# Transformer layers: sparse, differential and forgetting attention, convolution mixer, gated FFNs

A Trainium2 kernel in Tile, and a series of changes to it. Each change is traced through the code, then its result is given.

The kernel keeps activations channel-major as [128, 512] chunks and splits most fp32 matmul operands into a rounded high part and a residual, so `mm3` forms a product from three matmuls. The PE runs in code order under `manual_schedule`. `Weave` and `pipeline` interleave independent projection work with the attention units, whose `apply` generators are advanced step by step. Big activations live in twelve slots of tag `B`, weights in `whp` and `wxp`, and PSUM is shared by five `b` banks and three `s` banks. In the convolution layer the 31 taps of a chunk are divided between the PE, a ScalarE/GpSimd sum and VectorE, and a layer norm computed by halves of the tokens feeds the last projection; Tile orders all of this from the order of reads and writes in the code.

## The inputs

The reference program's inputs, by name, type and shape:

~~~text
x: float32 [1, 512, 1024]
attn_pre_norm: float32 [1, 1024]
w_in: float32 [1, 1024, 2840]
lambda_q1: float32 [1, 64]
lambda_k1: float32 [1, 64]
lambda_q2: float32 [1, 64]
lambda_k2: float32 [1, 64]
diff_subln: float32 [1, 128]
k_cmp_pos: float32 [1, 32, 64]
k_cmp_w1: float32 [1, 2048, 256]
k_cmp_w2: float32 [1, 256, 64]
v_cmp_pos: float32 [1, 32, 64]
v_cmp_w1: float32 [1, 2048, 256]
v_cmp_w2: float32 [1, 256, 64]
w_out: float32 [1, 1024, 1024]
attn_post_norm: float32 [1, 1024]
ffn_pre_norm: float32 [1, 1024]
w_gate: float32 [1, 1024, 2816]
w_up: float32 [1, 1024, 2816]
w_down: float32 [1, 2816, 1024]
ffn_post_norm: float32 [1, 1024]
norm_mix_pre_2: float32 [2, 1024]
norm_mix_post_2: float32 [2, 1024]
norm_ffn_pre_2: float32 [2, 1024]
norm_ffn_post_2: float32 [2, 1024]
w_in_2: float32 [1, 1024, 3080]
b_forget_2: float32 [1, 8]
w_short_conv_2: float32 [1, 3, 512]
w_out_2: float32 [1, 1024, 1024]
w_pw1_2: float32 [1, 1024, 2048]
b_pw1_2: float32 [1, 2048]
w_dw_2: float32 [1, 31, 1024]
b_dw_2: float32 [1, 1024]
ln_g_2: float32 [1, 1024]
ln_b_2: float32 [1, 1024]
w_pw2_2: float32 [1, 1024, 1024]
b_pw2_2: float32 [1, 1024]
w_ffn_in_2: float32 [2, 1024, 5632]
w_ffn_out_2: float32 [2, 2816, 1024]
~~~

## The kernel

This version passes the check below. Parts that the changes do not touch are left out, as marked.

~~~python
from contextlib import ExitStack
from itertools import chain
import numpy as np
import concourse.bass as bass
import concourse.tile as tile
from concourse import mybir
from concourse._compat import with_exitstack
F32 = mybir.dt.float32
F32R = mybir.dt.float32r
BF16 = mybir.dt.bfloat16
AF = mybir.ActivationFunctionType
ALU = mybir.AluOpType
AX = mybir.AxisListType.X
MUL, ADD, SUB = ALU.mult, ALU.add, ALU.subtract
P = 128
S = 512
D = 1024
KC = D // P
DFF = 2816
NH = DFF // P
THIRDS = ((0, 8), (8, 8), (16, 6))
EPS = 1e-6
LN_EPS = 1e-5
NEG = -1e30
NC = 31
TAPS = 31
DQ, DK, DV, NQ, CK, CV, SK, SV, WK, WV, GT = (
    0, 512, 1024, 1536, 2048, 2176, 2304, 2432, 2560, 2688, 2816)
GB2, GC2, XA2, Q2, K2, V2, F2 = 0, 512, 1024, 1536, 2048, 2560, 3072
def _unit_list():
# ... lines 31 to 43 left out
    u += [("p2", c) for c in range(8)]
    return {k: i for i, k in enumerate(u)}
UNITS = _unit_list()
COLS = {}
def _col(name, n):
    COLS[name] = (sum(w for _, w in COLS.values()), n)
for _n in ("attn_pre", "attn_post", "ffn_pre", "ffn_post", "mix_pre0", "mix_post0", "ffn_pre0",
           "ffn_post0", "mix_pre1", "mix_post1", "ffn_pre1", "ffn_post1", "b_dw", "ln_g", "ln_b", "b_pw2"):
    _col(_n, 8)
_col("b_pw1", 16)
_col("w_dw", 8 * TAPS)
_col("w_short", 12)
_col("subln", 1)
# ... lines 57 to 59 left out
NCOLS = sum(w for _, w in COLS.values())
CONST = {}
for _n, _w in (("causal", 128), ("tri", 128), ("bm", 4), ("rowok", 16), ("cmpmask", 512),
               ("cos", 512), ("sin", 512)):
    CONST[_n] = (sum(w for _, w in CONST.values()), _w)
NCONST = sum(w for _, w in CONST.values())
NPT1 = 1
L1_WANT = (0.5,) * 17 + (0.9,)
L2_WANT = (2.5,)
TURN = 1
KD = 15
NPE = (7,) * 5 + (16, 16, 12)
NPOOL = (11,) * 5 + (8, 8, 8)
NSUM = 6
NLATE = 5
CB = 9
NDIAG = max(NPE)
@with_exitstack
def kernel_body(ctx: ExitStack, tc: tile.TileContext, xT, cols_d, const_d, cw2_d, wts, outT):
    nc = tc.nc
    from concourse.masks import make_identity
    ctx.enter_context(tc.manual_schedule(engines={mybir.EngineType.PE}))
    constp = ctx.enter_context(tc.tile_pool(name="const", bufs=1))
    blkp = ctx.enter_context(tc.tile_pool(name="blk", bufs=12))
    rawp = ctx.enter_context(tc.tile_pool(name="raw", bufs=3))
    whp = ctx.enter_context(tc.tile_pool(name="wh", bufs=3))
    tmpp = ctx.enter_context(tc.tile_pool(name="tmp", bufs=7))
    smp = ctx.enter_context(tc.tile_pool(name="sm", bufs=8))
    statp = ctx.enter_context(tc.tile_pool(name="stat", bufs=2))
    accp = ctx.enter_context(tc.tile_pool(name="accp", bufs=1))
    dramp = ctx.enter_context(tc.tile_pool(name="dram", bufs=1, space=bass.MemoryType.DRAM))
    psum = ctx.enter_context(tc.tile_pool(name="psb", bufs=5, space=bass.MemoryType.PSUM))
    psum_s = ctx.enter_context(tc.tile_pool(name="pss", bufs=3, space=bass.MemoryType.PSUM))
    def blk(dt=F32):
        return blkp.tile([P, 4, S], dt, name="B", tag="B")
    def tmp(dt=F32):
        return tmpp.tile([P, S], dt, name="t", tag="t")
    def small(n=16):
        return smp.tile([P, n], F32, name="sm", tag="sm%d" % n)
    def bank(tag="b"):
        return psum.tile([P, S], F32, name=tag, tag="b")
    def sbank():
        return psum_s.tile([P, S], F32, name="s", tag="s")
    FULL = slice(0, S)
    HALF = (slice(0, S // 2), slice(S // 2, S))
    cols = constp.tile([P, NCOLS], F32, name="cols")
    gain0 = constp.tile([P, 8], F32, name="gain0")
    nc.sync.dma_start(out=gain0, in_=cols_d[:, 0:8])
    ident = constp.tile([P, P], F32, name="ident")
    make_identity(nc, ident)
    identb = constp.tile([P, P], BF16, name="identb")
    nc.gpsimd.tensor_copy(identb, ident)
    ones = constp.tile([P, P], F32, name="ones")
    nc.gpsimd.memset(ones, 1.0)
    mhalf = constp.tile([P, 4], F32, name="mhalf")
    nc.gpsimd.memset(mhalf, -0.5)
    maskn = constp.tile([P, P], BF16, name="maskn")
    maskp = constp.tile([P, P], BF16, name="maskp")
    tri = constp.tile([P, P], F32, name="tri")
    def col(name, i=0, n=1):
        o = COLS[name][0] + i
        return cols[:, o:o + n]
    wpools = [whp]
    wcount = [0]
    def wload(key, n=1024, lo=None, pool=None):
        raw = rawp.tile([P, 1024], F32, name="raw", tag="raw")
        nc.sync.dma_start(out=raw[:, :n], in_=wts[UNITS[key], :, :n])
        if pool is None:
            pool = wpools[wcount[0] % len(wpools)]
            wcount[0] += 1
        if pool is blkp:
            t = blk(F32R).rearrange("p c t -> p (c t)")
            hi, lw = t[:, 0:1024], t[:, 1024:2048]
        else:
            hi = pool.tile([P, 1024], F32R, name="whi", tag="whi")
            lw = pool.tile([P, 1024], F32R, name="wlo", tag="wlo")
        nc.scalar.activation(hi[:, :n], raw[:, :n], AF.Copy)
        (lo or nc.vector).tensor_tensor(lw[:, :n], raw[:, :n], hi[:, :n].bitcast(F32), op=SUB)
        return hi, lw
    def mm3(out, terms, start=True, stop=True):
        n = len(terms)
        for k, (ah, al, bh, bl) in enumerate(terms):
            nc.tensor.matmul(out, al, bh, start=start and k == 0, stop=False)
            nc.tensor.matmul(out, ah, bl, start=False, stop=False)
            nc.tensor.matmul(out, ah, bh, start=False, stop=stop and k == n - 1)
    class Act:
        def __init__(self, nch=8):
            self.h = [blk(F32R) for _ in range((nch + 3) // 4)]
            self.l = [blk(F32R) for _ in range((nch + 3) // 4)]
        def hi(self, c, ts=FULL):
            return self.h[c // 4][:, c % 4, ts]
        def lo(self, c, ts=FULL):
            return self.l[c // 4][:, c % 4, ts]
        def put(self, c, src, scale=None, ts=FULL):
            hi, lo = self.hi(c, ts), self.lo(c, ts)
            if scale is None:
                nc.scalar.activation(hi, src, AF.Copy)
                nc.vector.tensor_tensor(lo, src, hi.bitcast(F32), op=SUB)
            else:
                nc.scalar.activation(hi, src, AF.Copy, scale=scale)
                nc.vector.scalar_tensor_tensor(lo, src, scale, hi.bitcast(F32), op0=MUL, op1=SUB)
    def unit_mm(ps, w, act, k0, nk, woff=0, start=True, stop=True, ts=FULL):
        hi, lo = w
        mm3(ps, [(hi[:, woff + j * P:woff + (j + 1) * P], lo[:, woff + j * P:woff + (j + 1) * P],
                  act.hi(k0 + j, ts), act.lo(k0 + j, ts)) for j in range(nk)], start, stop)
    def unit_gen(ps, w, act, nk=KC, k0=0, woff=0, step=1, ts=FULL):
        for j in range(0, nk, step):
            n = min(step, nk - j)
            unit_mm(ps, w, act, k0 + j, n, woff + j * P, j == 0, j + n == nk, ts)
            yield 0.65 * n * (ts.stop - ts.start) / S
    def token_gen(ps, act, i, wv, step, n):
        for k in range(0, KC, 2):
            token_mm(ps, act, i, wv, step, n, (k, k + 1))
            yield 0.65 * n / 256
    def run(gen):
        for _ in gen:
            pass
    class Weave:
        def __init__(self, fill):
            self.fill = fill
            self.credit = 0.0
            self.over = False
        def want(self, t):
            self.credit += t
            while self.credit > 0 and not self.over:
                c = next(self.fill, None)
                if c is None:
                    self.over = True
                else:
                    self.credit -= c
        def until(self, cond):
            while not cond() and not self.over:
                c = next(self.fill, None)
                if c is None:
                    self.over = True
                else:
                    self.credit -= c
    class Start:
        def __init__(self, keys, pools):
            self.w = [wload(k, pool=p) for k, p in zip(keys, pools)]
            self.ps = None
        def step(self, act, k, ts):
            if self.ps is None:
                self.ps = [bank("mm") if n < 3 else sbank() for n in range(len(self.w))]
            for w, ps in zip(self.w, self.ps):
                o = slice(k * P, (k + 1) * P)
                mm3(ps[:, ts], [(w[0][:, o], w[1][:, o], act.hi(k, ts), act.lo(k, ts))], k == 0, k == KC - 1)
    class Stat:
        def __init__(self):
            self.acc = accp.tile([P, S], F32, name="acc", tag="acc")
            self.n = {}
            self.extra = [[], []]
        def add(self, src, ts=FULL, last=False):
            key = ts.start, ts.stop
            if last:
                t = tmp()
                nc.scalar.activation(t[:, ts], src, AF.Square)
                for h in range(2):
                    if ts == FULL or ts == HALF[h]:
                        self.extra[h].append(t)
            elif not self.n.get("any") and not self.n.get(key):
                nc.scalar.activation(self.acc[:, ts], src, AF.Square)
            else:
                t = tmp()
                nc.scalar.activation(t[:, ts], src, AF.Square)
                nc.gpsimd.tensor_tensor(self.acc[:, ts], self.acc[:, ts], t[:, ts], op=ADD)
            self.n[key] = 1
            if ts == FULL:
                self.n["any"] = 1
    def colsum(srcs, tiles=range(4)):
        ps = sbank()
        for i in tiles:
            for k, s in enumerate(srcs):
                nc.tensor.matmul(ps[:, i:i + 1], s[:, i * P:(i + 1) * P], ones[:, 0:1],
                                 start=k == 0, stop=k == len(srcs) - 1)
        return ps
    def bcast(src, tiles=range(4)):
        ps = sbank()
        for i in tiles:
            nc.tensor.transpose(ps[:, i * P:(i + 1) * P], src[:, i:i + 1].to_broadcast([P, P]), ident)
        return ps
    class Rstd:
        def __init__(self, stat):
            self.stat = stat
            self.rc = statp.tile([P, 4], F32, name="rc", tag="rc")
            self.R = statp.tile([P, S], F32, name="R", tag="R")
        def one(self, h):
            t = slice(2 * h, 2 * h + 2)
            ps = colsum([self.stat.acc] + self.stat.extra[h], range(2 * h, 2 * h + 2))
            ms = small(4)
            nc.vector.tensor_scalar(ms[:, t], ps[:, t], 1.0 / D, EPS, op0=MUL, op1=ADD)
            nc.gpsimd.tensor_tensor(self.rc[:, t], ms[:, t], mhalf[:, t], op=ALU.pow)
        def two(self, h):
            pr = bcast(self.rc, range(2 * h, 2 * h + 2))
            nc.scalar.activation(self.R[:, HALF[h]], pr[:, HALF[h]], AF.Copy)
        def within(self, gen, n1, n2):
            n = 0
            for _ in gen:
# ... lines 258 to 261 left out
                if n == n2:
                    self.two(0)
                    self.two(1)
    def transition(tail, fst, f, xs, gpost, gpre, start_keys, start_pools, pre_keys, start=None):
        if gpre and start is None:
            start = Start(start_keys, start_pools)
        act = Act() if gpre else None
        st = Stat() if gpre else None
        rs = Rstd(fst)
        def post(c, h):
            ts = HALF[h]
            x = xs[c // 4][:, c % 4, ts]
            t = tmp()
            nc.vector.scalar_tensor_tensor(t[:, ts], f[c // 4][:, c % 4, ts], col(gpost, c), rs.R[:, ts],
                                           op0=MUL, op1=MUL)
            (nc.gpsimd if c % 2 else nc.vector).tensor_tensor(x, x, t[:, ts], op=ADD)
            if gpre:
                act.put(c, x, scale=col(gpre, c), ts=ts)
                st.add(x, ts)
            else:
                nc.sync.dma_start(out=outT[c * P:(c + 1) * P, ts], in_=x)
        def go(c, h):
            if gpre:
                start.step(act, c, HALF[h])
        for t in tail:
            run(t(0))
        rest = Weave(chain(*[t(1) for t in tail]))
        rest.want(1.3)
        rs.one(0)
        rest.want(2.1)
        rs.two(0)
        post(0, 0)
        post(1, 0)
        rest.want(100)
        go(0, 0)
        post(2, 0)
        rs.one(1)
        go(1, 0)
        post(3, 0)
        go(2, 0)
        rs.two(1)
        go(3, 0)
        for c in range(4, 8):
            post(c, 0)
            go(c, 0)
        for c in range(8):
            post(c, 1)
            go(c, 1)
            if gpre and c in (1, 3) and pre_keys:
                key, n = pre_keys.pop(0)
                pre[key] = wload(key, n, pool=whp)
        return start, act, st
    pre = {}
    def out_first(key, kh, act, f, lo=None):
        for mp in range(4):
            w = wload((key, kh, mp), lo=lo)
            for mi in range(2):
                m = mp * 2 + mi
                ps = bank("mm")
                yield from unit_gen(ps, w, act, 4, 0, mi * 512)
                nc.scalar.activation(f[m // 4][:, m % 4, :], ps, AF.Copy)
    def out_second(key, kh, act, f, xs, gpost, gpre, start_keys, start_pools, pre_keys, last=iter(())):
        fst = Stat()
        tail = []
        ws = [wload((key, kh, mp), pool=whp) for mp in range(2)]
        ps = [bank("mm") for _ in range(4)]
        for k in range(4):
            if k == 3:
                run(last)
            for m in range(4):
                unit_mm(ps[m], ws[m // 2], act, k, 1, (m % 2) * 512 + k * P, k == 0, k == 3)
                if k < 3 and m in (0, 2):
                    next(last, None)
        def add(ps, m, ts):
            fm = f[m // 4][:, m % 4, ts]
            nc.vector.tensor_tensor(fm, ps[:, ts], fm, op=ADD)
            fst.add(fm, ts, last=m == 7)
        for m in range(4):
            add(ps[m], m, FULL)
        for mp in (2, 3):
            w = wload((key, kh, mp), pool=whp)
            for mi in range(2):
                def unit(ts, m=mp * 2 + mi, mi=mi, w=w):
                    ps = bank("mm")
                    yield from unit_gen(ps[:, ts], w, act, 4, 0, mi * 512, ts=ts)
                    add(ps, m, ts)
                tail.append(lambda h, unit=unit: unit(HALF[h]))
        return transition(tail, fst, f, xs, gpost, gpre, start_keys, start_pools, pre_keys)
    dscr = dramp.tile([8, 2, P, NDIAG * P], F32, name="dscr")
    def diag_jobs(pool):
        wsp = pool.tile([P, 2, 8 * TAPS], F32R, name="wsp")
        wd = col("w_dw", 0, 8 * TAPS)
        nc.scalar.activation(wsp[:, 0, :], wd, AF.Copy)
        nc.vector.tensor_tensor(wsp[:, 1, :], wd, wsp[:, 0, :].bitcast(F32), op=SUB)
        for c in range(KC):
            for i in range(2):
                for q in range(0, NPE[c], 4):
                    n = min(4, NPE[c] - q)
                    t = tmp()
                    nc.gpsimd.tensor_tensor(
                        t[:, :n * P].rearrange("p (k m) -> p k m", k=n), ident.unsqueeze(1).to_broadcast([P, n, P]),
                        wsp[:, i, c * TAPS + q:c * TAPS + q + n].bitcast(F32).unsqueeze(2).to_broadcast([P, n, P]),
                        op=MUL)
                    nc.sync.dma_start(out=dscr[c, i, :, q * P:(q + n) * P], in_=t[:, :n * P])
                    yield
    def ffn(l, xs, start, act, st, gpost, gpre, start_keys, start_pools, pre_keys=None, extra=None):
        rs = Rstd(st)
        R = rs.R
        wys = ExitStack()
        wyp = wys.enter_context(tc.tile_pool(name="wy", bufs=1))
# ... lines 372 to 427 left out
    class PT:
        def __init__(self, pool, i):
            self.h = pool.tile([P, 1408], F32R, name="pth%d" % i)
            self.l = pool.tile([P, 1408], F32R, name="ptl%d" % i)
            for t in (self.h, self.l):
                nc.gpsimd.memset(t[:, 0:P].bitcast(F32), 0.0)
        AV = ((0, 640, 512, 0), (1, 256, 384, 128), (2, 1152, 256, 256), (3, 0, 256, 256))
        def fill(self, p):
            def piece(parts, off):
                ps = bank("pt")
                for n, (i, kb) in enumerate(parts):
                    nc.tensor.transpose(ps[:, n * P:(n + 1) * P], p[i][:, kb * P:(kb + 1) * P], ident)
                n = len(parts) * P
                nc.scalar.activation(self.h[:, off:off + n], ps[:, :n], AF.Copy)
                nc.vector.tensor_tensor(self.l[:, off:off + n], ps[:, :n], self.h[:, off:off + n].bitcast(F32), op=SUB)
# ... lines 443 to 445 left out
        def av(self, out, passes, start, stop):
            n = 0
            for kb, off, w, q0 in self.AV:
                for lhs, which in passes:
# ... lines 450 to 452 left out
                    n += 1
    def scores(q, k1, k2, i, mask):
        n = (i + 1) * P
        w = max(256, n)
# ... lines 457 to 462 left out
    def rows(ppool):
        p = ppool.tile([P, 1280], F32, name="p", tag="p")
        return [p[:, o:o + n] for o, n in ((0, 128), (128, 256), (384, 384), (768, 512))]
    def softmax_rows(ppool, q, k1, k2):
        nm, sm = small(4), small(4)
        ps_ = rows(ppool)
        for i in range(4):
            s, n = scores(q, k1, k2, i, maskn)
            nc.vector.tensor_reduce(nm[:, i:i + 1], s[:, :n], axis=AX, op=ALU.max, negate=True)
            nc.scalar.activation(ps_[i], s[:, :n], AF.Exp, bias=nm[:, i:i + 1], accum_out=sm[:, i:i + 1])
        return ps_, sm
    def fold_halves(av, dst):
        t = tmp()
        nc.scalar.activation(t[0:64], av[64:128], AF.Copy)
        nc.vector.tensor_tensor(dst, av[0:64], t[0:64], op=ADD)
    def token_mm(ps, act, i, wv, step, n, ks=range(KC)):
        mm3(ps, [(act.hi(k)[:, i * P:(i + 1) * P], act.lo(k)[:, i * P:(i + 1) * P],
                  wv[k // step][0][:, (k % step) * n:(k % step) * n + n],
                  wv[k // step][1][:, (k % step) * n:(k % step) * n + n]) for k in ks],
            ks[0] == 0, ks[-1] == KC - 1)
    def pipeline(units, fil, want, hooks={}):
        prev, tail = None, iter(())
        for k, u in enumerate(units + [None]):
            w = want[min(k, len(want) - 1)]
            if k in hooks:
                hooks[k]()
            for i in range(4):
                if u:
                    u.score(i)
                adv(tail)
                fil(k).want(w)
                if prev and i == TURN:
                    prev.turn()
            run(tail)
            if prev:
                tail = iter(prev.apply())
                adv(tail)
                fil(k).want(w)
            prev = u
        return tail
    def adv(gen, n=1):
        for _ in range(n):
            next(gen, None)
    with ExitStack() as es:
        l1 = es.enter_context(tc.tile_pool(name="l1", bufs=1))
        xs0 = [blk() for i in range(2)]
        cR = l1.tile([P, S], F32, name="cR")
        sR = l1.tile([P, S], F32, name="sR")
        con = blk().rearrange("p c t -> p (c t)")[:, 0:788]
        bm = l1.tile([P, 4], F32, name="bm")
        rowok = l1.tile([P, 16], F32, name="rowok")
        cmpb = l1.tile([P, S], BF16, name="cmpb")
        def xload(c):
            nc.sync.dma_start(out=xs0[c // 4][:, c % 4, :], in_=xT[c * P:(c + 1) * P, :])
        xload(0)
        w0 = wload(("in1", "ksA"))
        xload(1)
        w1 = wload(("in1", "ksB"))
        for c in range(2, KC):
            xload(c)
        act = Act()
        st = Stat()
        start = Start((), ())
        start.w = [w0, w1]
# ... lines 527 to 542 left out
        def cst(name):
            o, n = CONST[name]
            return con[:, o:o + n]
# ... lines 546 to 550 left out
        nc.gpsimd.tensor_copy(rowok, cst("rowok"))
        def proj(key, lo=None):
            w = wload(key, lo=lo)
            ps = bank("mm")
            unit_mm(ps, w, act, 0, KC)
            return ps
        def rope_gen(name, q, lo=None):
            ws = [wload(("in1", name + n), lo=lo) for n in "AB"]
            ps = []
            for w in ws:
                ps.append(bank("mm"))
                yield from unit_gen(ps[-1], w, act)
            scr[name] = rope_pair(name, q, ps)
        scr = {}
        def rope_pair(name, q, AB):
            A, B = AB
# ... lines 567 to 577 left out
            d = dramp.tile([4, P, S], F32, name="scr_" + name)
# ... lines 579 to 581 left out
        def load_rows(d, order):
            t = blk(F32R)
            for n, i in enumerate(order):
                nc.sync.dma_start(out=t[32 * n:32 * n + 32].bitcast(F32),
                                  in_=d[i].rearrange("(m r) t -> r m t", m=4))
            return t
        def load_q(d):
            return load_rows(d, (0, 1, 2, 3))
        def load_k(d):
            return load_rows(d, (0, 1, 2, 3)), load_rows(d, (2, 3, 0, 1))
        VC = [l1.tile([P, 4, P], F32R, name="vc%d" % g) for g in range(2)]
        PC = [[l1.tile([P, S], F32R, name="pc%d%d" % (g, i)) for i in range(2)] for g in range(2)]
        gates = l1.tile([P, 4, 24], F32, name="gates")
        nlam = l1.tile([P, 1], F32, name="nlam")
        sub8 = l1.tile([P, 1], F32, name="sub8")
        ptp = es.enter_context(tc.tile_pool(name="pt1", bufs=1))
        pp = es.enter_context(tc.tile_pool(name="p1", bufs=2))
        PTs = [PT(ptp, i) for i in range(NPT1)]
        npt = [0]
        def next_pt():
            npt[0] += 1
            return PTs[npt[0] % len(PTs)]
        KA, KB = load_k(rope_pair("ks", False, start.ps[0:2]))
        Q = [load_q(rope_pair("nq0", True, pq))]
        VV = blk(F32R)
# ... lines 607 to 621 left out
        cp = cpp.enter_context(tc.tile_pool(name="cmp", bufs=1))
# ... lines 623 to 643 left out
        cw2 = cp.tile([P, 2, 2, 64], F32, name="cw2")
# ... lines 645 to 659 left out
        def compress(s):
# ... lines 661 to 668 left out
            for w4 in range(4):
                raw = rawp.tile([P, 1024], F32, name="raw", tag="raw")
# ... lines 671 to 687 left out
            hT = cp.tile([P, 2, 62], F32, name="hT%d" % s)
# ... lines 689 to 709 left out
            else:
                for g in range(2):
                    rep = cp.tile([P, 2, P], F32, name="rep%d" % g)
# ... lines 713 to 719 left out
                    vt = cp.tile([P, P], F32R, name="vt%d" % g)
# ... lines 721 to 762 left out
        def dv_gen(c):
            if not dvt:
                dvt.extend((blk(F32R), blkx.tile([P, 4, S], F32R, name="dvl")))
# ... lines 766 to 798 left out
        blkx = es.enter_context(tc.tile_pool(name="blkx", bufs=1))
# ... lines 800 to 805 left out
            def __init__(self, g, hh, src):
                self.g, self.hh, self.src = g, hh, src
# ... lines 808 to 823 left out
            def turn(self):
                self.pt = next_pt()
                self.pt.fill(self.p)
# ... lines 827 to 844 left out
        def load_d(i):
            qk[i] = (load_q(scr["dq%d" % i]),) + load_k(scr["dk%d" % i])
        class DiffUnit:
            def __init__(self, hd):
                self.hd = hd
# ... lines 850 to 870 left out
            def turn(self):
                self.pt = next_pt()
                self.pt.fill(self.p)
            def apply(self):
# ... lines 875 to 883 left out
                ms = small(4)
                nc.vector.tensor_tensor(ms, f0, f0, op=MUL)
                nc.vector.scalar_tensor_tensor(ms, cs[:, 0:4], 1.0 / P, ms, op0=MUL, op1=MUL)
                nc.vector.tensor_scalar(ms, ms, EPS, None, op0=ADD)
                w = small(4)
                nc.gpsimd.tensor_tensor(w, ms, mhalf, op=ALU.pow)
                nc.vector.tensor_tensor(w, w, f0, op=MUL)
                yield
                pr = bcast(w)
                rd = tmp()
                nc.scalar.activation(rd, pr, AF.Copy)
                o = tmp()
                nc.vector.scalar_tensor_tensor(o, av, sub8, rd, op0=MUL, op1=MUL)
                mixd.put(hd, o)
        def out_gen():
            f1.extend(blk() for _ in range(2))
            yield from out_first("wo1", 1, mixn, f1, lo=gp)
        units = [NsaUnit(g, hh, src) for g in range(2) for hh in range(4) for src in range(2)]
        units += [DiffUnit(hd) for hd in range(4)]
        fills = [Weave(chain(rope_gen("dq1", True, gp), rope_gen("dk1", False, gp), dv_gen(0), dv_gen(1))),
                 Weave(iter(())), Weave(out_gen())]
        def load_first():
            fills[0].want(100)
            load_d(0)
        last = pipeline(units, lambda k: fills[0 if k < KD else 1 if k < 17 else 2], L1_WANT,
                 {KD: load_first, 17: lambda: load_d(1)})
        for _ in range(2):
            fills[2].want(1.3)
            adv(last)
        fills[2].want(100)
        f = f1
    wxp = ctx.enter_context(tc.tile_pool(name="wx", bufs=3))
    starts = (wxp, wxp, wxp, whp)
    wpools.append(wxp)
    def reload_x(src):
        xs = [blk() for _ in range(2)]
        for i in range(2):
            nc.sync.dma_start(out=xs[i], in_=src[i * 512:(i + 1) * 512, :].rearrange("(c p) t -> p c t", p=P))
        return xs
    def ffn_keys(l):
        return [(n, l, j) for j in range(2) for n in ("fg", "fu")]
    def ffn_pre(l):
        return [((n, l, 2), 1024) for n in ("fg", "fu")]
    xs = reload_x(xT)
    start, act, st = out_second("wo1", 0, mixd, f, xs, "attn_post", "ffn_pre", ffn_keys(0), starts, ffn_pre(0), last)
    with tc.tile_pool(name="wsp", bufs=1) as wsp:
        start, act, st = ffn(0, xs, start, act, st, "ffn_post", "mix_pre0",
                             [("in2", n, c) for c in range(2) for n in ("q", "k")], starts,
                             [(("vf", 0), 792), (("vf", 1), 792)], wsp)
    with ExitStack() as es:
        xd = dramp.tile([D, S], F32, name="xd")
        for i in range(2):
            nc.sync.dma_start(out=xd[i * 512:(i + 1) * 512, :].rearrange("(c p) t -> p c t", p=P), in_=xs[i])
        l2 = es.enter_context(tc.tile_pool(name="l2", bufs=1))
        ptp = es.enter_context(tc.tile_pool(name="pt2", bufs=1))
        pp = es.enter_context(tc.tile_pool(name="p2", bufs=2))
        rs = Rstd(st)
        rc, R = rs.rc, rs.R
        def proj2(key, lo=None):
            w = wload(key, lo=lo)
            ps = bank("mm")
            yield from unit_gen(ps, w, act)
            return ps
        fl = l2.tile([P, 4, 8], F32, name="fl")
        def v_gen(wv, n, step):
            V = blk(F32R)
# ... lines 950 to 962 left out
        def split2(c, ps, sc, dsts):
            t = tmp()
            nc.vector.tensor_tensor(t, ps, R, op=MUL)
            H, L = tmp(F32R), tmp(F32R)
# ... lines 967 to 973 left out
        QF, KF = [blk(F32R)], [(blk(F32R), blk(F32R))]
        vg = v_gen([pre.pop(("vf", i), None) or wload(("vf", i), n, pool=whp) for i, n in enumerate((792, 792, 528))],
                   264, 3)
        def pieces():
            for k, t in enumerate(vg):
                yield t
                if k == 7:
                    for c in range(2):
                        split2(c, start.ps[2 * c], -0.125, QF)
                        split2(c, start.ps[2 * c + 1], 1.0, KF[0])
# ... lines 984 to 991 left out
        lf = l2.tile([P, 32], F32, name="lf")
# ... lines 993 to 1006 left out
        def conv_chunk(c):
            up = l2.tile([P, S + 2], F32, name="up")
# ... lines 1009 to 1027 left out
        def filler2():
            for c in (2, 3):
                yield from qk_more(c)
            wv = [wload(("v2", i), pool=whp, lo=gp) for i in range(2)]
            yield from v_gen(wv, 256, 4)
            for c in range(4):
                yield from conv_chunk(c)
        class FoxUnit:
            def __init__(self, h):
                self.h = h
# ... lines 1038 to 1057 left out
            def turn(self):
                self.pt = PTs[0]
                self.pt.fill(self.p)
# ... lines 1061 to 1075 left out
        def out2():
            f.extend(blk() for _ in range(2))
            yield from out_first("wo2", 0, mixa[0], f)
# ... lines 1079 to 1085 left out
        cc = l2.tile([P, 4, 8], F32, name="cc")
        ncc = l2.tile([P, 4, 8], F32, name="ncc")
# ... lines 1088 to 1097 left out
    with ExitStack() as es:
        l3 = es.enter_context(tc.tile_pool(name="l3", bufs=1))
        gtp = es.enter_context(tc.tile_pool(name="gt", bufs=3))
        ytp = es.enter_context(tc.tile_pool(name="yt", bufs=3))
        sqp = es.enter_context(tc.tile_pool(name="sq", bufs=2))
        rs = Rstd(st)
        R = rs.R
        cv = [blk() for _ in range(2)]
        PAD = TAPS - 1
        mu = l3.tile([P, S], F32, name="mu")
        rstd = l3.tile([P, S], F32, name="rstd")
        nshift = l3.tile([P, S], F32R, name="nshift")
        identr = l3.tile([P, P], F32R, name="identr")
        nc.scalar.activation(identr, ident, AF.Copy)
        s1 = l3.tile([P, S], F32, name="s1")
# ... lines 1113 to 1123 left out
        def gate(c):
# ... lines 1125 to 1127 left out
            uh, ul = u2[:, 0:PAD + S], u2[:, 544:544 + PAD + S]
            nc.gpsimd.memset(up[:, 0:PAD], 0.0)
            zg, ta = [gtp.tile([P, S], F32, name="g", tag="g") for _ in range(2)]
            nc.vector.tensor_tensor(zg, pg, R, op=MUL)
            nc.scalar.activation(zg, zg, AF.Sigmoid, bias=col("b_pw1", 8 + c))
            nc.vector.tensor_tensor(ta, pa, R, op=MUL)
            yield
            nc.vector.scalar_tensor_tensor(up[:, PAD:], ta, col("b_pw1", c), zg, op0=ADD, op1=MUL)
            nc.scalar.activation(uh, up, AF.Copy)
            yield
            nc.vector.tensor_tensor(ul, up, uh.bitcast(F32), op=SUB)
            gated[c] = up, uh, ul
        def diag_load(c):
            res = []
            for q in range(0, NPE[c], 8):
                n = min(8, NPE[c] - q)
                pool = wpools[wcount[0] % len(wpools)] if c < 5 else whp
                wcount[0] += 1
                d2 = [pool.tile([P, 1024], F32R, name="d" + t, tag=t) for t in ("whi", "wlo")]
                for i in range(2):
                    nc.sync.dma_start(out=d2[i][:, :n * P].bitcast(F32), in_=dscr[c, i, :, q * P:(q + n) * P])
                res += [(k, d2[0][:, (k - q) * P:(k - q + 1) * P], d2[1][:, (k - q) * P:(k - q + 1) * P])
                        for k in range(q, q + n)]
            return res
        def pe_taps(c, pcv, diag, uh, ul, ts=FULL, part=slice(None)):
            last = diag[part][-1][0] == NPE[c] - 1
            t0, t1 = ts.start, ts.stop
            mm3(pcv[:, ts], [(dh, dl, uh[:, k + t0:k + t1], ul[:, k + t0:k + t1]) for k, dh, dl in diag[part]],
                diag[part][0][0] == 0, last and c < 2)
            if last and c >= 2:
                nc.tensor.matmul(pcv[:, ts], identr, nshift[:, ts], start=False, stop=True)
        def long_conv(c, pcv, up, ts=FULL):
            tap = lambda k: col("w_dw", c * TAPS + k)
            x = lambda k: up[:, k + ts.start:k + ts.stop]
            k1 = NPE[c]
            k0 = k1 + NPOOL[c]
            y2 = ytp.tile([P, S], F32, name="y", tag="y")[:, ts]
            nc.scalar.activation(y2, x(k1), AF.Identity, scale=tap(k1), bias=col("b_dw", c))
            for k in range(k1 + 1, k0):
                t = tmp()[:, ts]
                nc.scalar.activation(t, x(k), AF.Copy, scale=tap(k))
                nc.gpsimd.tensor_tensor(y2, y2, t, op=ADD)
            yield
            y = cv[c // 4][:, c % 4, ts]
            z = scr[:, c % 2, ts]
            late = c == 0 or c >= NLATE
            for n, k in enumerate(range(k0, TAPS)):
                o = y if n % 2 else z
                if n == 0 or n == 1 and late:
                    nc.vector.tensor_scalar(o, x(k), tap(k), None, op0=MUL)
                else:
                    nc.vector.scalar_tensor_tensor(o, x(k), tap(k), pcv[:, ts] if n == 1 else o, op0=MUL, op1=ADD)
                yield
            nc.vector.tensor_tensor(y, y, z, op=ADD)
            yield
            if late:
                nc.vector.tensor_tensor(y, y, pcv[:, ts], op=ADD)
                yield
            nc.vector.tensor_tensor(y, y, y2, op=ADD)
        def sums(c, d):
            if c == 0:
                nc.scalar.activation(s2, d, AF.Square)
                nc.gpsimd.tensor_copy(s1, d)
                return
            t = sqp.tile([P, S], F32, name="q", tag="q")
            nc.scalar.activation(t, d, AF.Square)
            if c < NSUM:
                nc.gpsimd.tensor_tensor(s1, s1, d, op=ADD)
                nc.gpsimd.tensor_tensor(s2, s2, t, op=ADD)
                if c == NSUM - 1:
                    pend.append((s1, s2))
            else:
                pend.append((d, t))
# ... lines 1201 to 1209 left out
        for c in range(KC - 1):
# ... lines 1211 to 1224 left out
            adv(nxt)
            adv(conv, 2)
            if c + 4 < KC:
                pre["p1g", c + 4] = wload(("p1g", c + 4))
            elif c == 6:
                start.w.append(wload(("p2", 3), pool=whp))
            adv(nxt)
            if c == 1:
                pm = bank("mm")
                nc.tensor.matmul(pm, ones, ds[0], start=True, stop=True)
                nc.scalar.activation(nshift, pm, AF.Copy, scale=-1.0 / P)
            if c in (1, 2):
                nc.vector.tensor_tensor(ds[c - 1], ds[c - 1], nshift.bitcast(F32), op=ADD)
            if c:
                sums(c - 1, ds[c - 1])
            if c + 3 < KC:
                run(pair(c + 3))
            run(conv)
        c = KC - 1
        up, uh, ul = gated[c]
        pcv = sbank()
        diag = diag_load(c)
        sums(c - 1, ds[c - 1])
        first, late = pend[:1], pend[1:]
        psd = [bank("mm") for _ in range(2)]
        for h, ts in enumerate(HALF):
            nc.tensor.matmul(psd[h][:, ts], ones, first[0][0][:, ts], start=True, stop=False)
        early = small(8)
        pa = colsum([first[0][0]])
        nc.vector.tensor_scalar(early[:, 0:4], pa[:, 0:4], 1.0 / D, None, op0=MUL)
        pb = colsum([first[0][1]])
        nc.vector.tensor_scalar(early[:, 4:8], pb[:, 0:4], 1.0 / D, LN_EPS, op0=MUL, op1=ADD)
        q = sqp.tile([P, S], F32, name="q", tag="q")
        late.append((ds[c], q))
        m1, ms, rc = small(4), small(4), small(4)
        def square(h):
            nc.scalar.activation(q[:, HALF[h]], ds[KC - 1][:, HALF[h]], AF.Square)
        def stats(h):
            ts, t = HALF[h], slice(2 * h, 2 * h + 2)
            e = slice(4 + 2 * h, 6 + 2 * h)
            tiles = range(2 * h, 2 * h + 2)
            pa = colsum([d for d, _ in late], tiles)
            for k, (d, _) in enumerate(late):
                nc.tensor.matmul(psd[h][:, ts], ones, d[:, ts], start=False, stop=k == len(late) - 1)
            pb = colsum([t for _, t in late], tiles)
            nc.scalar.activation(mu[:, ts], psd[h][:, ts], AF.Copy, scale=1.0 / D)
            yield
            nc.vector.scalar_tensor_tensor(m1[:, t], pa[:, t], 1.0 / D, early[:, t], op0=MUL, op1=ADD)
            nc.vector.tensor_tensor(m1[:, t], m1[:, t], m1[:, t], op=MUL)
            nc.vector.tensor_tensor(m1[:, t], early[:, e], m1[:, t], op=SUB)
            nc.vector.scalar_tensor_tensor(ms[:, t], pb[:, t], 1.0 / D, m1[:, t], op0=MUL, op1=ADD)
            nc.gpsimd.tensor_tensor(rc[:, t], ms[:, t], mhalf[:, t], op=ALU.pow)
            yield
            pr = bcast(rc, tiles)
            nc.scalar.activation(rstd[:, ts], pr[:, ts], AF.Copy)
        pe_taps(c, pcv, diag, uh, ul, HALF[0])
        pe_taps(c, pcv, diag, uh, ul, HALF[1])
        run(long_conv(c, pcv, up, HALF[0]))
        square(0)
        nc.scalar.activation(ytp.tile([P, S], F32, name="y", tag="y")[:, 0:4], mhalf, AF.Silu)
        st0, st1 = stats(0), stats(1)
        conv = long_conv(c, pcv, up, HALF[1])
        adv(st0)
        adv(conv, CB)
        adv(st0)
        run(conv)
        run(st0)
        vact = Act()
        items = [(c, ts) for ts in HALF for c in range(KC)]
        n = len(items)
        def part(i):
            return ds[items[i][0]][:, items[i][1]]
        def centre(i):
            if i < n:
                nc.vector.tensor_tensor(part(i), part(i), mu[:, items[i][1]], op=SUB)
        def scale(i):
            if i < n:
                nc.vector.tensor_tensor(part(i), part(i), rstd[:, items[i][1]], op=MUL)
        def silu(i):
            if i < n:
                c = items[i][0]
                nc.scalar.activation(part(i), part(i), AF.Silu, scale=col("ln_g", c), bias=col("ln_b", c))
        with tc.manual_schedule(engines={mybir.EngineType.Activation}):
            for i in range(2):
                centre(i)
                scale(i)
            silu(0)
            square(1)
            for i, (c, ts) in enumerate(items):
                nc.scalar.activation(vact.hi(c, ts), part(i), AF.Copy)
                centre(i + 2)
                scale(i + 2)
                silu(i + 1)
                nc.vector.tensor_tensor(vact.lo(c, ts), part(i), vact.hi(c, ts).bitcast(F32), op=SUB)
                start.step(vact, c, ts)
                if i in (2, 4, 5):
                    adv(st1)
        f = [blk() for _ in range(2)]
        fst = Stat()
        tail = []
        for m in range(KC):
            w = None if m < 4 else wload(("p2", m), pool=whp if m > 4 else None)
            def pw2(ts, m=m, w=w):
                if m < 4:
                    ps = start.ps[m]
                else:
                    ps = bank("mm")
                    yield from unit_gen(ps[:, ts], w, vact, ts=ts)
                fm = f[m // 4][:, m % 4, ts]
                nc.scalar.activation(fm, ps[:, ts], AF.Identity, bias=col("b_pw2", m))
                fst.add(fm, ts, last=m == 7)
            if m < 5:
                run(pw2(FULL))
            else:
                tail.append(lambda h, pw2=pw2: pw2(HALF[h]))
    start, act, st = transition(tail, fst, f, xs, "mix_post1", "ffn_pre1", ffn_keys(2), starts, ffn_pre(2))
    ffn(2, xs, start, act, st, "ffn_post1", None, None, None)
def _chunk(W, k0, nk, cols):
    w = W[k0 * P:(k0 + nk) * P][:, cols]
    return w.reshape(nk, P, -1).transpose(1, 0, 2).reshape(P, -1)
def _pack_weights(a):
    out = np.zeros((len(UNITS), P, 1024), np.float32)
    def put(key, w):
        out[UNITS[key], :, :w.shape[1]] = w
    def halves(bases, which):
        return np.concatenate([np.arange(b + 32 * which, b + 32 * which + 32) for b in bases])
    W = a["w_in"][0]
# ... lines 1352 to 1389 left out
    W = a["w_in_2"][0]
# ... lines 1391 to 1398 left out
    W = a["w_pw1_2"][0]
# ... lines 1400 to 1406 left out
    def put(name, w):
        o, n = COLS[name]
        out[:, o:o + n] = w
# ... lines 1410 to 1427 left out
def _constants():
    out = np.zeros((P, NCONST), np.float32)
    def put(name, w):
        o, n = CONST[name]
        out[:, o:o + n] = w
# ... lines 1433 to 1443 left out
    put("cos", np.tile(np.cos(ang), (4, 1)))
    put("sin", np.tile(np.sin(ang), (4, 1)))
    return out
def kernel(**inputs):
# ... lines 1448 to 1459 left out
    args = [nc.dram_tensor(n, v.shape, mybir.dt.from_np(v.dtype), kind="ExternalInput").ap() for n, v in arrays.items()]
    out = nc.dram_tensor("out_0_dram", (D, S), F32, kind="ExternalOutput").ap()
# ... lines 1462 to 1466 left out
~~~

## The check

Each version is built for the chip and then run in the instruction-level simulator with its race detector on. The run must end, and the outputs must be finite and agree with the reference within bounds. A version can fail by a data race (a PSUM bank conflict among them), a semaphore race, a deadlock, NaN or inf, wrong values, a read of memory that it has not written, or a refusal by the build. The simulator fills memory that was never written with NaN and refuses most reads of bytes that still belong to an earlier tile. Tile gives a tile its slot at its first write; tiles of one tag take their slots in the order in which the code first writes them, while other ready work may be reordered; a deadlock over slots is found when the kernel is built.

## Change 1, to the kernel above

This one passes the check and is taken as given; a later change starts from it.

~~~diff
--- before.py
+++ after.py
@@ -925,7 +925,7 @@
     def ffn_pre(l):
         return [((n, l, 2), 1024) for n in ("fg", "fu")]
     xs = reload_x(xT)
-    start, act, st = out_second("wo1", 0, mixd, f, xs, "attn_post", "ffn_pre", ffn_keys(0), starts, ffn_pre(0), last)
+    start, act, st = out_second("wo1", 0, mixd, f, xs, "attn_post", "ffn_pre", ffn_keys(0), starts, ffn_pre(0))
     with tc.tile_pool(name="wsp", bufs=1) as wsp:
         start, act, st = ffn(0, xs, start, act, st, "ffn_post", "mix_pre0",
                              [("in2", n, c) for c in range(2) for n in ("q", "k")], starts,
@@ -1278,13 +1278,13 @@
             pr = bcast(rc, tiles)
             nc.scalar.activation(rstd[:, ts], pr[:, ts], AF.Copy)
         pe_taps(c, pcv, diag, uh, ul, HALF[0])
-        pe_taps(c, pcv, diag, uh, ul, HALF[1])
         run(long_conv(c, pcv, up, HALF[0]))
         square(0)
         nc.scalar.activation(ytp.tile([P, S], F32, name="y", tag="y")[:, 0:4], mhalf, AF.Silu)
         st0, st1 = stats(0), stats(1)
         conv = long_conv(c, pcv, up, HALF[1])
         adv(st0)
+        pe_taps(c, pcv, diag, uh, ul, HALF[1])
         adv(conv, CB)
         adv(st0)
         run(conv)
~~~

## Change 2, on top of change 1

~~~diff
--- before.py
+++ after.py
@@ -64,12 +64,12 @@
     CONST[_n] = (sum(w for _, w in CONST.values()), _w)
 NCONST = sum(w for _, w in CONST.values())
 NPT1 = 1
-L1_WANT = (0.5,) * 17 + (0.9,)
+L1_WANT = (0.55,) * 17 + (1.3,)
 L2_WANT = (2.5,)
 TURN = 1
-KD = 15
+KD = 14
 NPE = (7,) * 5 + (16, 16, 12)
-NPOOL = (11,) * 5 + (8, 8, 8)
+NPOOL = (10,) * 5 + (8, 8, 8)
 NSUM = 6
 NLATE = 5
 CB = 9
@@ -320,32 +320,23 @@
                 ps = bank("mm")
                 yield from unit_gen(ps, w, act, 4, 0, mi * 512)
                 nc.scalar.activation(f[m // 4][:, m % 4, :], ps, AF.Copy)
-    def out_second(key, kh, act, f, xs, gpost, gpre, start_keys, start_pools, pre_keys, last=iter(())):
+    def out_second(key, kh, act, f, xs, gpost, gpre, start_keys, start_pools, pre_keys):
         fst = Stat()
         tail = []
-        ws = [wload((key, kh, mp), pool=whp) for mp in range(2)]
-        ps = [bank("mm") for _ in range(4)]
-        for k in range(4):
-            if k == 3:
-                run(last)
-            for m in range(4):
-                unit_mm(ps[m], ws[m // 2], act, k, 1, (m % 2) * 512 + k * P, k == 0, k == 3)
-                if k < 3 and m in (0, 2):
-                    next(last, None)
-        def add(ps, m, ts):
-            fm = f[m // 4][:, m % 4, ts]
-            nc.vector.tensor_tensor(fm, ps[:, ts], fm, op=ADD)
-            fst.add(fm, ts, last=m == 7)
-        for m in range(4):
-            add(ps[m], m, FULL)
-        for mp in (2, 3):
+        for mp in range(4):
             w = wload((key, kh, mp), pool=whp)
             for mi in range(2):
-                def unit(ts, m=mp * 2 + mi, mi=mi, w=w):
+                m = mp * 2 + mi
+                def unit(ts, m=m, mi=mi, w=w):
                     ps = bank("mm")
+                    fm = f[m // 4][:, m % 4, ts]
                     yield from unit_gen(ps[:, ts], w, act, 4, 0, mi * 512, ts=ts)
-                    add(ps, m, ts)
-                tail.append(lambda h, unit=unit: unit(HALF[h]))
+                    nc.vector.tensor_tensor(fm, ps[:, ts], fm, op=ADD)
+                    fst.add(fm, ts, last=m == 7)
+                if mp < 2:
+                    run(unit(FULL))
+                else:
+                    tail.append(lambda h, unit=unit: unit(HALF[h]))
         return transition(tail, fst, f, xs, gpost, gpre, start_keys, start_pools, pre_keys)
     dscr = dramp.tile([8, 2, P, NDIAG * P], F32, name="dscr")
     def diag_jobs(pool):
@@ -905,12 +896,10 @@
         def load_first():
             fills[0].want(100)
             load_d(0)
-        last = pipeline(units, lambda k: fills[0 if k < KD else 1 if k < 17 else 2], L1_WANT,
+        pipeline(units, lambda k: fills[0 if k < KD else 1 if k < 17 else 2], L1_WANT,
                  {KD: load_first, 17: lambda: load_d(1)})
-        for _ in range(2):
-            fills[2].want(1.3)
-            adv(last)
-        fills[2].want(100)
+        fil = fills[2]
+        fil.want(100)
         f = f1
     wxp = ctx.enter_context(tc.tile_pool(name="wx", bufs=3))
     starts = (wxp, wxp, wxp, whp)
@@ -1278,13 +1267,13 @@
             pr = bcast(rc, tiles)
             nc.scalar.activation(rstd[:, ts], pr[:, ts], AF.Copy)
         pe_taps(c, pcv, diag, uh, ul, HALF[0])
+        pe_taps(c, pcv, diag, uh, ul, HALF[1])
         run(long_conv(c, pcv, up, HALF[0]))
         square(0)
         nc.scalar.activation(ytp.tile([P, S], F32, name="y", tag="y")[:, 0:4], mhalf, AF.Silu)
         st0, st1 = stats(0), stats(1)
         conv = long_conv(c, pcv, up, HALF[1])
         adv(st0)
-        pe_taps(c, pcv, diag, uh, ul, HALF[1])
         adv(conv, CB)
         adv(st0)
         run(conv)
~~~

The change retunes `L1_WANT`, `KD` and `NPOOL`, rebuilds `out_second` unit by unit, discards the generator that `pipeline` returns, and moves a `pe_taps` call back. Two things are to be checked: whether `load_d(0)` at `KD = 14` finds free slots of tag `B`, and whether the last `DiffUnit.apply` reaches `mixd.put` before `out_second` reads that chunk of `mixd`.

`load_first` now runs at `k = 14`, and it calls `fills[0].want(100)` before `load_d(0)`. The `rope_gen` units that read `act` are therefore issued before the loads. `Act()` with eight chunks holds two `h` and two `l` tiles of tag `B`; `load_q` asks for one tile and `load_k` for two, so these four returned slots cover them.

`units` has 16 `NsaUnit` and 4 `DiffUnit` entries, so `pipeline` ends at `k = 20`. There the `adv(tail)` calls in the inner loop finish `hd = 2`, `tail = iter(prev.apply())` starts `hd = 3`, and `adv(tail)` takes one step. `apply` has a `yield` after `nc.vector.tensor_tensor(w, w, f0, op=MUL)`, ahead of `mixd.put(hd, o)`, and one step cannot pass it. The caller now drops the returned generator, so chunk 3 of `mixd` is never put.

The first unit of `out_second` reads `act.hi(3)` at `j = 3`. That `B` tile took its slot when an earlier chunk was put, so the bytes of chunk 3 still belong to the slot's previous tile. A chip would multiply stale data.

Verdict: it reads memory that it has not written, or goes out of bounds.

Result: the version read memory that it had not written, or went out of bounds.

~~~text
RuntimeError: Attempt to read data for sbuf tensor B_1081 (id: 161) accessed memory that's potentially conflicting with
  - B_945 (line 94, id: 144)
~~~

## Change 3, to the kernel above

~~~diff
--- before.py
+++ after.py
@@ -68,11 +68,15 @@
 L2_WANT = (2.5,)
 TURN = 1
 KD = 15
-NPE = (7,) * 5 + (16, 16, 12)
+NPE = (7,) * 5 + (16, 16, 20)
 NPOOL = (11,) * 5 + (8, 8, 8)
 NSUM = 6
 NLATE = 5
-CB = 9
+LPE = (12, 20)
+LPOOL = (8, 6)
+LCUT = (8, 14)
+LPOS = (4, 2)
+LST = (3, 4, 5, 5)
 NDIAG = max(NPE)
 @with_exitstack
 def kernel_body(ctx: ExitStack, tc: tile.TileContext, xT, cols_d, const_d, cw2_d, wts, outT):
@@ -1149,18 +1153,17 @@
                 res += [(k, d2[0][:, (k - q) * P:(k - q + 1) * P], d2[1][:, (k - q) * P:(k - q + 1) * P])
                         for k in range(q, q + n)]
             return res
-        def pe_taps(c, pcv, diag, uh, ul, ts=FULL, part=slice(None)):
-            last = diag[part][-1][0] == NPE[c] - 1
+        def pe_taps(c, pcv, diag, uh, ul, ts=FULL, last=True):
             t0, t1 = ts.start, ts.stop
-            mm3(pcv[:, ts], [(dh, dl, uh[:, k + t0:k + t1], ul[:, k + t0:k + t1]) for k, dh, dl in diag[part]],
-                diag[part][0][0] == 0, last and c < 2)
+            mm3(pcv[:, ts], [(dh, dl, uh[:, k + t0:k + t1], ul[:, k + t0:k + t1]) for k, dh, dl in diag],
+                diag[0][0] == 0, last and c < 2)
             if last and c >= 2:
                 nc.tensor.matmul(pcv[:, ts], identr, nshift[:, ts], start=False, stop=True)
-        def long_conv(c, pcv, up, ts=FULL):
+        def long_conv(c, pcv, up, ts=FULL, k1=None, npool=None):
             tap = lambda k: col("w_dw", c * TAPS + k)
             x = lambda k: up[:, k + ts.start:k + ts.stop]
-            k1 = NPE[c]
-            k0 = k1 + NPOOL[c]
+            k1 = k1 or NPE[c]
+            k0 = k1 + (npool or NPOOL[c])
             y2 = ytp.tile([P, S], F32, name="y", tag="y")[:, ts]
             nc.scalar.activation(y2, x(k1), AF.Identity, scale=tap(k1), bias=col("b_dw", c))
             for k in range(k1 + 1, k0):
@@ -1245,50 +1248,53 @@
         pcv = sbank()
         diag = diag_load(c)
         sums(c - 1, ds[c - 1])
-        first, late = pend[:1], pend[1:]
-        psd = [bank("mm") for _ in range(2)]
-        for h, ts in enumerate(HALF):
-            nc.tensor.matmul(psd[h][:, ts], ones, first[0][0][:, ts], start=True, stop=False)
-        early = small(8)
-        pa = colsum([first[0][0]])
-        nc.vector.tensor_scalar(early[:, 0:4], pa[:, 0:4], 1.0 / D, None, op0=MUL)
-        pb = colsum([first[0][1]])
-        nc.vector.tensor_scalar(early[:, 4:8], pb[:, 0:4], 1.0 / D, LN_EPS, op0=MUL, op1=ADD)
+        pcv2 = bank("mm")
+        early, m1, m2, ms, rc = small(8), small(4), small(4), small(4), small(4)
         q = sqp.tile([P, S], F32, name="q", tag="q")
-        late.append((ds[c], q))
-        m1, ms, rc = small(4), small(4), small(4)
+        def early_sums():
+            pa = colsum([d for d, _ in pend])
+            nc.vector.tensor_scalar(early[:, 0:4], pa[:, 0:4], 1.0 / D, None, op0=MUL)
+            pb = colsum([t for _, t in pend])
+            nc.vector.tensor_scalar(early[:, 4:8], pb[:, 0:4], 1.0 / D, LN_EPS, op0=MUL, op1=ADD)
         def square(h):
             nc.scalar.activation(q[:, HALF[h]], ds[KC - 1][:, HALF[h]], AF.Square)
         def stats(h):
             ts, t = HALF[h], slice(2 * h, 2 * h + 2)
             e = slice(4 + 2 * h, 6 + 2 * h)
             tiles = range(2 * h, 2 * h + 2)
-            pa = colsum([d for d, _ in late], tiles)
-            for k, (d, _) in enumerate(late):
-                nc.tensor.matmul(psd[h][:, ts], ones, d[:, ts], start=False, stop=k == len(late) - 1)
-            pb = colsum([t for _, t in late], tiles)
-            nc.scalar.activation(mu[:, ts], psd[h][:, ts], AF.Copy, scale=1.0 / D)
+            pa = colsum([ds[KC - 1]], tiles)
+            pb = colsum([q], tiles)
             yield
             nc.vector.scalar_tensor_tensor(m1[:, t], pa[:, t], 1.0 / D, early[:, t], op0=MUL, op1=ADD)
-            nc.vector.tensor_tensor(m1[:, t], m1[:, t], m1[:, t], op=MUL)
-            nc.vector.tensor_tensor(m1[:, t], early[:, e], m1[:, t], op=SUB)
-            nc.vector.scalar_tensor_tensor(ms[:, t], pb[:, t], 1.0 / D, m1[:, t], op0=MUL, op1=ADD)
+            nc.vector.tensor_tensor(m2[:, t], m1[:, t], m1[:, t], op=MUL)
+            nc.vector.tensor_tensor(m2[:, t], early[:, e], m2[:, t], op=SUB)
+            nc.vector.scalar_tensor_tensor(ms[:, t], pb[:, t], 1.0 / D, m2[:, t], op0=MUL, op1=ADD)
             nc.gpsimd.tensor_tensor(rc[:, t], ms[:, t], mhalf[:, t], op=ALU.pow)
+            yield
+            pm = bcast(m1, tiles)
+            nc.scalar.activation(mu[:, ts], pm[:, ts], AF.Copy)
             yield
             pr = bcast(rc, tiles)
             nc.scalar.activation(rstd[:, ts], pr[:, ts], AF.Copy)
-        pe_taps(c, pcv, diag, uh, ul, HALF[0])
-        pe_taps(c, pcv, diag, uh, ul, HALF[1])
-        run(long_conv(c, pcv, up, HALF[0]))
+        pe_taps(c, pcv, diag[:LPE[0]], uh, ul, HALF[0])
+        diag = diag[:LPE[1]]
+        conv = long_conv(c, pcv, up, HALF[0], LPE[0], LPOOL[0])
+        adv(conv, LPOS[0])
+        early_sums()
+        run(conv)
+        pe_taps(c, pcv2, diag[:LCUT[0]], uh, ul, HALF[1], False)
         square(0)
         nc.scalar.activation(ytp.tile([P, S], F32, name="y", tag="y")[:, 0:4], mhalf, AF.Silu)
         st0, st1 = stats(0), stats(1)
-        conv = long_conv(c, pcv, up, HALF[1])
+        conv = long_conv(c, pcv2, up, HALF[1], LPE[1], LPOOL[1])
         adv(st0)
-        adv(conv, CB)
+        pe_taps(c, pcv2, diag[LCUT[0]:LCUT[1]], uh, ul, HALF[1], False)
+        nb = TAPS - LPE[1] - LPOOL[1] + 2
+        adv(conv, nb)
         adv(st0)
-        run(conv)
+        adv(st0)
         run(st0)
+        pe_taps(c, pcv2, diag[LCUT[1]:], uh, ul, HALF[1])
         vact = Act()
         items = [(c, ts) for ts in HALF for c in range(KC)]
         n = len(items)
@@ -1309,7 +1315,6 @@
                 centre(i)
                 scale(i)
             silu(0)
-            square(1)
             for i, (c, ts) in enumerate(items):
                 nc.scalar.activation(vact.hi(c, ts), part(i), AF.Copy)
                 centre(i + 2)
@@ -1317,8 +1322,10 @@
                 silu(i + 1)
                 nc.vector.tensor_tensor(vact.lo(c, ts), part(i), vact.hi(c, ts).bitcast(F32), op=SUB)
                 start.step(vact, c, ts)
-                if i in (2, 4, 5):
-                    adv(st1)
+                if i == LPOS[1]:
+                    run(conv)
+                    square(1)
+                adv(st1, LST.count(i))
         f = [blk() for _ in range(2)]
         fst = Stat()
         tail = []
~~~

The change splits the last conv chunk's taps per half, accumulates `HALF[1]` in `pcv2`, derives `mu` by `bcast` of `m1`, and finishes `HALF[1]` inside the activation loop. Two things are to be checked: whether `stats(1)` writes `mu` and `rstd` before `centre` and `scale` read their `HALF[1]`, and whether the third `diag_load` pair gets a `whp` slot before the PE needs it.

`stats` now has three yields and four steps: the sums, then `m1`, `ms` and `rc`, then `mu`, then `rstd`. `LST = (3, 4, 5, 5)` takes them at the ends of iterations 3, 4, 5 and 5. Item 8 is the first of `HALF[1]`, and `centre(i + 2)` and `scale(i + 2)` reach it in iteration 6, after both writes. Their inputs are ready too: `run(conv)` and `square(1)` stand in iteration 2, and the calls for `pcv2` issue 8 + 6 + 6 taps, opened at tap 0 and closed by `nshift`, before the loop.

`whp` has three slots per tag. `("p2", 3)` holds one until `start.step` is done, and the pairs for taps 0-7 and 8-15 take the others. On the PE, `HALF[0]` reads taps 0-11 and `diag[:LCUT[0]]` then finishes taps 0-7, all from loaded pairs. Only `diag[LCUT[1]:]`, taps 14-19, needs the third pair, so the first pair's slot is free by then. `pcv2` and three tiles of `start.ps` use four of five `b` slots.

Verdict: it passes the check.

Result: the version passed the check.

## Change 4, on top of change 3

~~~diff
--- before.py
+++ after.py
@@ -76,7 +76,7 @@
 LPOOL = (8, 6)
 LCUT = (8, 14)
 LPOS = (4, 2)
-LST = (3, 4, 5, 5)
+LST = (4, 5, 6, 6)
 NDIAG = max(NPE)
 @with_exitstack
 def kernel_body(ctx: ExitStack, tc: tile.TileContext, xT, cols_d, const_d, cw2_d, wts, outT):
~~~

The change sets `LST` to `(4, 5, 6, 6)`, so the four steps of `stats(1)` are issued in later iterations of the activation loop. Two things are to be checked: whether `mu[:, HALF[1]]` and `rstd[:, HALF[1]]` are written before the `centre(i + 2)` and `scale(i + 2)` that first read them, and whether `q[:, HALF[1]]` is written before `stats(1)` sums it.

`items` lists the eight chunks of `HALF[0]` and then those of `HALF[1]`, so item 8 is the first that needs the second half's statistics. `stats` has three yields: its third step writes `mu[:, ts]` and its fourth `rstd[:, ts]`. With `LST = (4, 5, 6, 6)`, `adv(st1, LST.count(i))` issues both steps at the end of iteration 6. In that iteration `centre(i + 2)` has already been issued for item 8, and it reads `mu[:, HALF[1]]`.

The tile `mu` took its slot when `stats(0)` wrote `HALF[0]`; the printed writer of the other 256 columns is the step still to come. Those bytes belong to the memory's earlier tile when VectorE reads them. `scale(8)` reads `rstd[:, HALF[1]]` too early as well, but it follows `centre(8)` on the same data, so `mu` is met first. A chip would subtract stale values.

`square(1)` stands in iteration 2 (`LPOS[1]`), after `run(conv)`, and the first step of `stats(1)` sums `q` in iteration 4. That place holds.

Verdict: it reads memory that it has not written, or goes out of bounds.

Result: the version read memory that it had not written, or went out of bounds.

~~~text
RuntimeError: Attempt to read data for sbuf tensor mu_11651 (id: 1405) accessed memory that's potentially conflicting with
  - whi_11119 (line 138, id: 1342)
~~~

## Change 5, on top of change 3

~~~diff
--- before.py
+++ after.py
@@ -1276,13 +1276,9 @@
             yield
             pr = bcast(rc, tiles)
             nc.scalar.activation(rstd[:, ts], pr[:, ts], AF.Copy)
-        pe_taps(c, pcv, diag[:LPE[0]], uh, ul, HALF[0])
-        diag = diag[:LPE[1]]
-        conv = long_conv(c, pcv, up, HALF[0], LPE[0], LPOOL[0])
-        adv(conv, LPOS[0])
-        early_sums()
-        run(conv)
-        pe_taps(c, pcv2, diag[:LCUT[0]], uh, ul, HALF[1], False)
+        pe_taps(c, pcv, diag, uh, ul, HALF[0])
+        pe_taps(c, pcv, diag, uh, ul, HALF[1])
+        run(long_conv(c, pcv, up, HALF[0]))
         square(0)
         nc.scalar.activation(ytp.tile([P, S], F32, name="y", tag="y")[:, 0:4], mhalf, AF.Silu)
         st0, st1 = stats(0), stats(1)
~~~

The change runs all of `diag` into `pcv` for both halves, uses the default tap split for `HALF[0]`, and drops the `early_sums()` call and the first `pe_taps` into `pcv2`. Two things are to be checked: whether `early` is written before `stats` reads it, and whether `pcv2[:, HALF[1]]` receives every PE tap in a group opened with `start`.

`early` is written only inside `early_sums`, whose call is removed, and `stats(0)` reads `early[:, t]`. The first call into `pcv2` now begins at tap 8, so `diag[0][0] == 0` is false: no matmul opens the group, and taps 0-7 are missing. Both are faults, and the second is one of the run; the slots are settled earlier, when the kernel is built.

`diag_load` makes three pairs for `NPE[7] = 20`: taps 0-7, 8-15 and 16-19, all in `whp` with three slots per tag. `("p2", 3)` was loaded there at `c == 6` and is read by `start.step` in the activation loop. The first two pairs fill the other two slots, so the third pair's DMA waits.

The PE keeps code order. `pe_taps(c, pcv, diag, uh, ul, HALF[0])` now reads taps 16-19, so it waits for the third pair. The first pair is released only after the next call, for `HALF[1]`; the second pair and `("p2", 3)` have readers later still. All three holders stand behind the waiting matmul, and the circle is closed.

Verdict: it deadlocks.

Result: the version deadlocked.

~~~text
DeadlockException: Deadlock detected!
Tile whi_13302 (needed by I-13304, InstActivation from kernel.py::140) is waiting for a slot of tag 'whi' (without tag= or offset=, a tile's tag is its name) of pool 'wx' (bufs=3); all of that tag's slots are held by whi_12583, whi_12589, whi_12700.
Tile dwlo_12733 (needed by I-12735, InstDMACopy from kernel.py::1152) is waiting for a slot of tag 'wlo' of pool 'wh' (bufs=3); all of that tag's slots are held by dwlo_12725, dwlo_12729, wlo_12711.
Tile dwhi_12732 (needed by I-12734, InstDMACopy from kernel.py::1152) is waiting for a slot of tag 'whi' of pool 'wh' (bufs=3); all of that tag's slots are held by dwhi_12724, dwhi_12728, whi_12710.
[cut]
~~~
